# A change to a kernel

A Trainium2 kernel in raw Bass. Each change is traced through the code before it is run; then its result is given, and at the end why.

## The inputs

From the reference program:

~~~python
D_MODEL = 1024
BATCH = 1
SEQ = 512
DEPTH = 1
CHUNK = 64
POOL_WIDTH = D_MODEL // 2
POOL_GROUPS = 4
POOL_GROUP_DIM = POOL_WIDTH // POOL_GROUPS
POOL_WINDOWS = (2, 4, 8, 16)
CONV_WIDTH = D_MODEL // 2
CONV_K = 31
D_FF = 4 * D_MODEL
IN_COLS = POOL_WIDTH + 2 * CONV_WIDTH + 2 * D_MODEL
EPS = 1e-6
NSA_HEADS = 8
NSA_KV_GROUPS = 2
NSA_HPG = NSA_HEADS // NSA_KV_GROUPS
NSA_HEAD_DIM = 64
N_NSA_BRANCH = 3
CMP_LEN = 32
CMP_STRIDE = 16
CMP_HIDDEN = 128
SLC_LEN = 64
SLC_TOPK = 16
WINDOW = 512
Q_BLOCK = 128
FORCE_SCORE = 1.0e4
GLA_HEADS = 4
GLA_DK = 64
GLA_DV = 128
GLA_GATE_RANK = 16
GLA_GATE_TAU = 16.0
GLA_CHUNK = 64
ROPE_THETA = 500000.0
ROPE_DIM = NSA_HEAD_DIM // 4
D_FF_2 = (8 * D_MODEL + 3 * 256 - 1) // (3 * 256) * 256
NEG_INF = -1e30
NSA_Q_COLS = NSA_HEADS * NSA_HEAD_DIM
NSA_KV_COLS = N_NSA_BRANCH * 2 * NSA_KV_GROUPS * NSA_HEAD_DIM
NSA_GATE_COLS = NSA_HEADS * N_NSA_BRANCH
GLA_QK_COLS = GLA_HEADS * GLA_DK
GLA_V_COLS = GLA_HEADS * GLA_DV
def setup_inputs(seed=0):
    out = dict(first_inputs(seed))
    for name, value in second_inputs(seed + 1).items():
        if name != "x":
            out[name + "_2"] = value
    return out
def setup_inputs(seed=0):
    import zlib
    import numpy as np
    out = dict(_drawn_inputs(seed))
    spreads = {}
    factors = {'conv_b': 2.851,
     'conv_ln_b': 5.95,
     'norm_mix_2': 6.48,
     'cmp_pe_k_2': 8.0,
     'cmp_pe_v_2': 38.038,
     'cmp_k_w1_2': 3.97,
     'cmp_k_w2_2': 4.038,
     'gla_gate_b_2': 5.708,
     'gla_norm_2': 8.0,
     'norm_ffn_2': 17.057}
    for name, (base, spread) in spreads.items():
        noise = np.random.default_rng([zlib.crc32(name.encode()), seed]).standard_normal(out[name].shape)
        drawn = base * np.exp(spread * noise) if base else spread * noise
        out[name] = jnp.asarray(drawn.astype(out[name].dtype))
    for name, factor in factors.items():
        out[name] = (out[name] * factor).astype(out[name].dtype)
    return out
~~~

## The kernel

This version passes the check below. Parts that the changes do not touch are left out, as marked.

~~~python
import numpy as np
import concourse.bass as bass
from concourse import mybir
from contextlib import ExitStack
P = 128
T = 512
D = 1024
KT = D // P
TT = T // P
POOL_G = 4
CONV_K = 31
CONV_C = 512
CC = CONV_C // P
EPS = 1e-6
SLAB = 256
HEADS, HD = 8, 64
N_CMP = 31
GLA_H, GLA_DK, GLA_DV = 4, 64, 128
SLC_LEN, SLC_TOPK, WINDOW = 64, 16, 512
assert T <= SLC_LEN * SLC_TOPK and T <= WINDOW
LEVELS = 7
KB = 1024
C2_Q, C2_KV, C2_GATE, C2_QG, C2_KG, C2_VG, C2_LR, C2_RG, C2_MG = 0, 512, 1280, 1304, 1560, 1816, 2328, 2344, 2856
ROWS = [("norm_mix_pre", 8), ("pool_scale", 4), ("conv_b", 4), ("conv_ln_g", 4), ("conv_ln_b", 4),
# ... lines 25 to 32 left out
N_ROWS = _at
class Count:
    def __init__(self, sem):
        self.sem, self.n, self.extra = sem, 0, 0
    def inc(self, ins):
        self.n += 1
        ins.then_inc(self.sem, 1)
    def wait(self, eng, back=0):
        eng.wait_ge(self.sem, self.n - back + self.extra)
    def enter(self, i, per):
        self.extra, self.start, self.per = i * per, self.n, per
    def leave(self, times):
        assert self.n - self.start == self.per, (self.n - self.start, self.per)
        self.n, self.extra = self.start + self.per * times, 0
# ... lines 47 to 78 left out
def build(nc, a, out):
    f32, f32r, bf16 = mybir.dt.float32, mybir.dt.float32r, mybir.dt.bfloat16
    ALU, ACT, AX = mybir.AluOpType, mybir.ActivationFunctionType, mybir.AxisListType
    ADD, SUB, MUL, MAX = ALU.add, ALU.subtract, ALU.mult, ALU.max
    def at(name, shape, dt, kb):
        return nc.alloc_sbuf_tensor_at(name, [P] + shape, dt, offset=16512 + int(kb * KB))
    def f(ap):
        return ap.bitcast(f32)
    XT = at("x_T", [KT, T], f32, 0)
    HHI, HLO = at("h_hi", [KT, T], f32r, 16), at("h_lo", [KT, T], f32r, 32)
    RING = 2
    RAW = [at(f"w_raw{i}", [KT, SLAB], f32, 48 + 8 * i) for i in range(RING)]
    WHI = [at(f"w_hi{i}", [KT, SLAB], f32r, 64 + 8 * i) for i in range(RING)]
    WLO = [at(f"w_lo{i}", [KT, SLAB], f32r, 80 + 8 * i) for i in range(RING)]
    CB = 96
    IDENT = at("ident", [P], f32, CB)
    INV = {n: at(f"inv{n}", [P], f32, CB + 0.5 * (1 + j)) for j, n in enumerate((1024, 512, 128))}
    PV, CW = at("param_cols", [P], f32, CB + 2), at("conv_cols", [P], f32, CB + 2.5)
    RECIP = at("recip", [POOL_G, 16], f32, CB + 3)
    EPSB = at("eps", [1], f32, CB + 3.25)
    TMP16 = at("pool_head", [16], f32, CB + 3.375)
    ROT = at("rot", [P], f32, CB + 3.5)
    CAUS32, CAUSB = at("causal32", [P], f32, CB + 4), at("causal", [P], bf16, CB + 4.5)
    IDENTB = at("ident_b", [P], bf16, CB + 4.75)
    CMPM32, CMPMB = at("cmp_mask32", [TT, 32], f32, CB + 5), at("cmp_mask", [TT, 32], bf16, CB + 5.5)
    ROWS_T, CROWS_T = at("param_rows", [P], f32, CB + 6), at("conv_rows", [P], f32, CB + 6.5)
    W2G = at("gla_w2", [GLA_H * GLA_DK], f32, CB + 7)
    SB = 105
    SQ = [at(f"sq{i}", [T], f32, SB + 2 * i) for i in range(2)]
    HS = [at(f"h_now{i}", [T], f32, SB + 4 + 2 * i) for i in range(2)]
    SQA, RS, RSTD = (at(n, [T], f32, SB + 8 + 2 * j) for j, n in enumerate(("sq_sum", "root", "rstd")))
    R1 = 119.5
    GT = at("gate_tanh", [2 * KT, T], f32, R1)
    XTOK = at("x_tok", [TT, D], f32, R1)
    XSQ = at("x_tok_squares", [D], f32, R1 + 16)
    DIAG = at("rstd_diagonals", [TT, P], f32, R1 + 20)
    SUM4, ROOT4 = at("x_square_sums", [TT], f32, R1 + 22), at("x_rms", [TT], f32, R1 + 22.125)
    VP = at("v_padded", [CC, 30 + T], f32, R1 + 32)
    CV = at("conv_out", [CC, T], f32, R1 + 40.5)
    PHI, PLO = at("pool_hi", [POOL_G, T], f32r, R1 + 48.5), at("pool_lo", [POOL_G, T], f32r, R1 + 56.5)
    CHI, CLO = at("conv_hi", [CC, T], f32r, R1 + 64.5), at("conv_lo", [CC, T], f32r, R1 + 72.5)
    PLD = at("pooled", [POOL_G, T], f32, R1 + 64.5)
    UP = [at(f"u_padded{i}", [16 + T], f32, R1 + (72.5, 84.5)[i]) for i in range(2)]
    S2 = [at(f"window_sum{i}", [16 + T], f32, R1 + 74.75 + 2.25 * i) for i in range(2)]
    POOLW = at("pool_w_sb", [POOL_G, P], f32, R1 + 82)
    SG = [at(f"glu_tanh{i}", [T], f32, SB + 4 + 2 * i) for i in range(2)]
    Y = at("y_T", [KT, T], f32, R1 + 66)
    HN = at("h_T", [KT, T], f32, R1 + 66)
    FHI = [at(f"f_hi{i}", [KT, T], f32r, R1 + 32 * i) for i in range(2)]
    FLO = [at(f"f_lo{i}", [KT, T], f32r, R1 + 16 + 32 * i) for i in range(2)]
    RL = [at(f"relu{i}", [T], f32, SB + 4 + 2 * i) for i in range(2)]
    FF = [at(f"f_now{i}", [T], f32, SB + 2 * i) for i in range(2)]
    G = [nc.alloc_psum_tensor(f"gemm{i}", [P, T], f32) for i in range(4)]
    M = [nc.alloc_psum_tensor(f"misc{i}", [P, T], f32) for i in range(4)]
    ctx = ExitStack()
    sems = {}
    def S(name):
        if name not in sems:
            sems[name] = ctx.enter_context(nc.semaphore(name))
        return sems[name]
    raw_ready = [S(f"raw_ready{i}") for i in range(RING)]
    evac = [S(f"evacuated{i}") for i in range(4)]
    PH, s_at, b_at = {}, 0, 0
# ... lines 142 to 146 left out
        PH[name] = (s_at, n, b_at, bps)
        s_at, b_at = s_at + n, b_at + n * bps
    N_SLABS = s_at
    BLOCKS_BEFORE = []
    for s0, n, b0, bps in PH.values():
        BLOCKS_BEFORE += [b0 + j * bps for j in range(n)]
    BLOCKS_BEFORE.append(b_at)
    PIECES = [4 if PH["nsa"][0] + 3 <= s < PH["nsa"][0] + 5 else 2 for s in range(N_SLABS)]
    def raw_full(s):
        return raw_ready[s % RING], 16 * sum(PIECES[s % RING:s + 1:RING])
    def wide(t):
        return t[:].rearrange("p k c -> p (k c)").rearrange("p (k c) -> p k c", c=2 * SLAB)
    def evac_at(m, i=0, per=0):
        return evac[m % 4], m // 4 + 2 + i * (per // 4)
    def part(t, s):
        if s == PH["small"][0]:
            return t[:, :, 0:P]
        return t[:, 0:6, :] if s >= PH["fdown2"][0] else t[:]
    def col(name, j=0, h=False):
        return PV[:, ROW0[name] + j:ROW0[name] + j + 1]
    def tiles(ap):
        return ap.rearrange("(k p) c -> p k c", p=P)
# ... lines 169 to 172 left out
    CONST_DMAS = 5
    ONEB, GTH, GATES = at("one", [1], f32, CB + 8), at("gate_tanh_small", [TT, 24], f32, CB + 8.125), at("gates", [TT, 24], f32, CB + 8.5)
    EL = at("gla_chunk_decay", [2, TT], f32, CB + 8.875)
    W1 = [at(f"cmp_w1_{i}", [16, P], f32, R1 + 8 * i) for i in range(2)]
    A = at("gla_attn", [GLA_H, T], f32, R1 + 16)
    OSB = at("gla_out", [GLA_H, T], f32, R1 + 16)
    RG = at("gla_gate", [GLA_H, T], f32, R1 + 24)
    QG, KG = at("q_gla", [2, T], f32, R1 + 32), at("k_gla", [2, T], f32, R1 + 36)
    VG = at("v_gla", [TT, GLA_H, GLA_DV], f32, R1 + 40)
    CUM, SMALL = at("log_decay", [2, T], f32, R1 + 48), at("lr_and_gates", [T], f32, R1 + 52)
    LEVM = at("level_masks", [LEVELS + 1, P], mybir.dt.uint8, R1 + 54)
    LEV32 = at("level_masks32", [LEVELS + 1, P], f32, R1 + 55)
    QL, KL = at("q_level", [2, T], f32, R1 + 55), at("k_level", [2, T], f32, R1 + 59)
    RESET = at("chunk_start", [T], f32, R1 + 59)
    RS4 = at("gla_roots", [T], f32, R1 + 55)
    ONE32 = at("one_32nd", [P], f32, CB + 6.5)
    ST = at("gla_state", [2, 3, GLA_DV], f32, R1 + 63)
    KTOK = at("k_tokens", [TT, GLA_H * GLA_DK], f32, SB + 4)
    VS = [at(f"v_stage{i}", [T], f32, SB + 10 + 2 * i) for i in range(2)]
    QR, QT = at("q_raw", [4, T], f32, R1 + 66), at("q_rope", [4, T], f32, R1 + 32)
    KR, VT = at("k_rope", [2, T], f32, R1 + 74), at("v_tokens", [2, TT, P], f32, R1 + 78)
    RAWC = at("kv_cmp_raw", [2, T], f32, R1 + 82)
    COS, SIN = at("cos", [T], f32, SB + 8), at("sin", [T], f32, R1 + 86)
    OBHI, OBLO = at("ob_hi", [4, T], f32r, R1 + 40), at("ob_lo", [4, T], f32r, R1 + 48)
    Z = at("cmp_windows", [4, T + 32], f32, R1 + 56)
    OA = at("oa_tokens", [TT, HEADS * HD], f32, R1 + 56)
    VBD = at("v_cmp_blocks", [2, 4 * HD], f32, R1 + 82)
    W2 = [at(f"cmp_w2_{i}", [HD], f32, CB + 6 + 0.25 * i) for i in range(2)]
    HX = [at(f"cmp_hidden{i}", [2 * 32], f32, R1 + 64.5 + 0.25 * i) for i in range(2)]
    HT = [at(f"cmp_tanh{i}", [2 * 32], f32, R1 + 65 + 0.25 * i) for i in range(2)]
    HB = at("cmp_bias", [2], f32, R1 + 65.5)
    KC = at("k_cmp", [32], f32, R1 + 65.625)
    KNOW = at("k_now", [T], f32, R1 + 84)
    PC, PCT = at("p_cmp", [TT, HEADS, 32], f32, SB), at("p_cmp_T", [2 * TT, P], f32, SB + 4)
    PB = [at(f"probs{i}", [2, T], f32, SB + 4 * i) for i in range(2)]
    PT = [at(f"probs_T{i}", [T], f32, SB + 8 + 2 * i) for i in range(2)]
    OTMP = at("o_scaled", [T], f32, SB + 12)
    MXC, SMC, FC = (at(n, [TT * HEADS], f32, R1 + 86 + 0.125 * j) for j, n in enumerate(("cmp_max", "cmp_sum", "cmp_factor")))
    NM = [at(f"row_max{i}", [2], f32, R1 + 86.5 + 0.0625 * i) for i in range(2)]
    NG = [at(f"neg_max{i}", [2], f32, R1 + 86.625 + 0.0625 * i) for i in range(2)]
    SUM = [at(f"row_sum{i}", [HEADS], f32, R1 + 86.75 + 0.0625 * i) for i in range(2)]
    FS = at("o_factor", [HEADS], f32, R1 + 86.875)
    OAHI, OALO = at("oa_hi", [4, T], f32r, R1 + 66), at("oa_lo", [4, T], f32r, R1 + 32)
    FG = [at(f"ffn_now{i}", [T], f32, R1 + 82 + 2 * i) for i in range(2)]
    OTK = at("out_tokens", [TT, D], f32, R1)
    read = [S(f"misc_read{i}") for i in range(4)]
    H2, F2 = 7 * KT, 4 * KT
    @block.sync
    def _(sp):
        for t in range(TT):
            sp.dma_start(XTOK[:, t, :], a["x"][0, t * P:(t + 1) * P, :]).then_inc(S(f"x_loaded{t}"), 16)
        def load(s, pieces):
            assert len(pieces) == PIECES[s]
            if s >= RING:
                sp.wait_ge(S("lo_done"), s - 1)
            for dst, src in pieces:
                sp.dma_start(dst, src).then_inc(raw_ready[s % RING], 16)
        def halves(s, w, k0, c0, kts=KT):
            h, raw = kts // 2, RAW[s % RING]
            return [(raw[:, 0:h, :], w[:, k0:k0 + h, c0:c0 + SLAB]),
                    (raw[:, h:kts, :], w[:, k0 + h:k0 + kts, c0:c0 + SLAB])]
        def run(name, w, k0=0, c0=0, kts=KT):
            s0, n = PH[name][0:2]
            for j in range(n):
                load(s0 + j, halves(s0 + j, w, k0, c0 + SLAB * j, kts))
# ... lines 238 to 256 left out
        s0 = PH["small"][0]
# ... lines 258 to 271 left out
        s0 = PH["branch2"][0]
# ... lines 273 to 275 left out
                          (raw[:, 4:8, :], w_ub[:, :, SLAB * j:SLAB * (j + 1)])])
        run("wout", tiles(a["w_out_2"][0]))
        w_g, w_u, w_d = (tiles(a[n][0]) for n in ("w_ffn_gate_2", "w_ffn_up_2", "w_ffn_down_2"))
        def gate_up(name, c0):
            s0, n = PH[name][0:2]
            for i in range(n // 2):
                for j, w in enumerate((w_g, w_u)):
                    load(s0 + j + 2 * i, halves(s0 + j + 2 * i, w, 0, c0 + SLAB * i))
        gate_up("fup0", 0)
        gate_up("fup1", 1024)
        run("fdown0", w_d)
        gate_up("fup2", 2048)
        run("fdown1", w_d, k0=KT)
        run("fdown2", w_d, k0=2 * KT, kts=6)
        for k in range(KT):
            sp.wait_ge(S("out_ready"), k + 1)
            sp.dma_start(out[0].rearrange("(t p) c -> p t c", p=P)[:, :, k * P:(k + 1) * P],
                         OTK[:, :, k * P:(k + 1) * P]).then_inc(S("stored"), 16)
        sp.wait_ge(S("stored"), 16 * KT)
    @block.tensor
    def _(pe):
        squares = Count(S("sq_used"))
        def gemm(s, m, kts, col0, hi, lo, ready=None):
            pe.wait_ge(evac[m % 4], m // 4 + 1)
            bank, first = G[m % 4], True
            for n, kt in enumerate(kts):
                if ready:
                    ready(n)
                for w, x in ((WHI, hi), (WHI, lo), (WLO, hi)):
                    last = n == len(kts) - 1 and w is WLO
                    mm = nc.tensor.matmul(bank[:], w[s % RING][:, kt, col0:col0 + P], x(n), start=first, stop=last)
                    first = False
            mm.then_inc(S("block_full"), 1)
        def slab(s, hi, lo, kts=range(KT), ready=None):
            pe.wait_ge(S("lo_done"), s + 1)
            for b in range(2):
                gemm(s, BLOCKS_BEFORE[s] + b, kts, P * b, hi, lo, ready if b == 0 else None)
        def h(t):
            return lambda n: t[:, n, :]
        def h_ready(base):
            return lambda n: pe.wait_ge(S("hlo_ready"), base + n + 1)
        def first_slab(s, blocks, hi_base, lo_base):
# ... lines 318 to 327 left out
            for b in range(blocks):
# ... lines 329 to 332 left out
                mm.then_inc(S("block_full"), 1)
        def run(name, hi, lo, kts=range(KT), ready=None, lo_slab=0, slabs=None, new_h=None):
            s0, n, _, _ = PH[name]
            n = slabs or n
            for s in range(s0 + lo_slab, s0 + lo_slab + n):
                if new_h and s == s0 + lo_slab:
                    first_slab(s, 2, *new_h)
                else:
                    slab(s, hi, lo, kts, ready)
        def mean_of_tiles(width, count, bank, ready_sem, base, done_sem, src=None):
            for k in range(count):
                if ready_sem:
                    pe.wait_ge(ready_sem, base + k + 1)
                x = src[:, k, :] if src is not None else SQ[k % 2][:]
                mm = nc.tensor.matmul(bank[:], INV[width][:], x, start=k == 0, stop=k == count - 1)
                if k < count - 1:
                    squares.inc(mm)
            mm.then_inc(done_sem, 1)
        def mean_of_sum(n, last):
            pe.wait_ge(S("sq_added"), KT * (n + 1))
            nc.tensor.matmul(M[0][:], INV[1024][:], SQA[:], start=True, stop=False)
            pe.wait_ge(*last)
            nc.tensor.matmul(M[0][:], INV[1024][:], SQ[1][:], start=False, stop=True).then_inc(S("mean_ready"), 1)
        pe.wait_ge(S("rows_loaded"), 48)
        nc.tensor.transpose(M[1][:, 0:N_ROWS], ROWS_T[0:N_ROWS, :], IDENT[0:N_ROWS, 0:N_ROWS]).then_inc(S("rows_transposed"), 1)
# ... lines 358 to 369 left out
        nc.tensor.matmul(M[0][:], INV[D][:], DIAG[:].rearrange("p t n -> p (t n)"), start=True, stop=True).then_inc(S("mean_ready"), 1)
# ... lines 371 to 377 left out
        def half_depth(name, j, hi, lo):
            s0, _, b0, _ = PH[name]
            pe.wait_ge(S("lo_done"), s0 + j + 1)
            for b in range(4):
                m = b0 + 4 * j + b
                pe.wait_ge(evac[m % 4], m // 4 + 1)
                for k in range(4):
                    for n, (w, x) in enumerate(((WHI, hi), (WHI, lo), (WLO, hi))):
                        mm = nc.tensor.matmul(G[m % 4][:], wide(w[(s0 + j) % RING])[:, k, P * b:P * b + P], x[:, k, :],
                                              start=k == 0 and n == 0, stop=k == 3 and n == 2)
                mm.then_inc(S("block_full"), 1)
# ... lines 389 to 411 left out
        def take(b):
            if misc[b].n or misc[b].extra:
                misc[b].wait(pe)
            misc[b].n += 1
            return M[b]
        hlo = H2
        s0, _, m0, _ = PH["small"]
        def plain(j):
            s = s0 + j
            slab(s, h(HHI), h(HLO))
# ... lines 422 to 432 left out
        def to_tokens(src, bank, sem):
            for t in range(TT):
                mm = nc.tensor.transpose(bank[:, t * P:(t + 1) * P], src[:, t * P:(t + 1) * P], IDENT[:])
            mm.then_inc(S(sem), 1)
        def v_head(hd):
            pe.wait_ge(*evac_at(BLOCKS_BEFORE[s0 + 3] + hd))
            to_tokens(VS[hd % 2], take(hd), "v_T")
# ... lines 440 to 460 left out
        def half(j, b):
            s = s0 + j
            m = BLOCKS_BEFORE[s] + b
            if b == 0:
                pe.wait_ge(S("lo_done"), s + 1)
            gemm(s, m, range(KT), P * b, h(HHI), h(HLO))
        def v_branch(i):
            pe.wait_ge(*evac_at(BLOCKS_BEFORE[s0 + 7] + 3 + 2 * i))
            to_tokens(VS[i], take(0), "vb_T")
        def gate_block(x):
            half(12 + x // 2, x % 2)
# ... lines 472 to 540 left out
        bank = take(0)
# ... lines 542 to 545 left out
        bank = take(1)
# ... lines 547 to 592 left out
        def scores(step, g):
            t, q = step // 4, step % 4
            bank, w = take(g), t * P
            qs = QT[64 * g:64 * g + 64, q, w:w + P]
            nc.tensor.matmul(bank[:, w:w + P], IDENTB[:], CAUSB[:], start=True, stop=False)
            if t:
                nc.tensor.matmul(bank[:, 0:w], qs, KNOW[64 * g:64 * g + 64, 0:w], start=False, stop=False)
            nc.tensor.matmul(bank[:, w:w + P], qs, KNOW[64 * g:64 * g + 64, w:w + P], start=False, stop=True).then_inc(S("scores_full"), 1)
        def transpose_probs(step, g):
            t, q = step // 4, step % 4
            misc[g].wait(pe)
            bank = take(2)
            for kb in range(t + 1):
                mm = nc.tensor.transpose(bank[:, kb * P:(kb + 1) * P], PB[q % 2][:, g, kb * P:(kb + 1) * P], IDENT[:])
            mm.then_inc(S("probs_T_full"), 1)
        def values(i, step, g):
            t, q = step // 4, step % 4
            hd = 4 * g + q
            for kb in range(t + 1):
                mm = nc.tensor.matmul(M[3][:, hd * HD:(hd + 1) * HD], PT[g][:, kb * P:(kb + 1) * P],
                                      VT[:, i, kb, g * 64:g * 64 + 64], start=kb == 0, stop=kb == t)
            mm.then_inc(S("pv_done"), 1)
# ... lines 615 to 641 left out
        s0, _, b0, _ = PH["branch2"]
        for k in range(4):
            misc[k].wait(pe)
        for j in range(4):
            pe.wait_ge(S("lo_done"), s0 + j + 1)
            for b in range(4):
                hi, lo = ((OAHI, OALO), (OBHI, OBLO))[b % 2]
                gemm(s0 + j, b0 + 4 * j + b, range(4 * (b % 2), 4 * (b % 2) + 4), P * (b // 2), h(hi), h(lo))
        run("wout", h(HHI), h(HLO), ready=h_ready(H2 + KT))
        mean_of_sum(2, (S("ysq_ready"), 2 * KT))
        fbase = H2 + 3 * KT
        run("fup0", h(HHI), h(HLO), new_h=(5 * KT, H2 + 2 * KT))
        run("fup1", h(HHI), h(HLO))
        run("fdown0", h(FHI[0]), h(FLO[0]), ready=h_ready(fbase))
        run("fup2", h(HHI), h(HLO))
        run("fdown1", h(FHI[1]), h(FLO[1]), ready=h_ready(fbase + KT))
        run("fdown2", h(FHI[0]), h(FLO[0]), kts=range(6), ready=h_ready(fbase + 2 * KT))
        mean_of_sum(3, (S("ysq_ready"), 3 * KT))
        for k in range(KT):
            pe.wait_ge(S("hs_ready"), 4 * KT + k + 1)
            if k >= 4:
                pe.wait_ge(S("out_ready"), k - 3)
            bank = M[k % 4]
            for t in range(TT):
                mm = nc.tensor.transpose(bank[:, t * P:(t + 1) * P], HS[k % 2][:, t * P:(t + 1) * P], IDENT[:])
            mm.then_inc(S("out_T"), 1)
    @block.scalar
    def _(act):
        for dst, src in [(IDENT[:], a["c_ident"]), (ROWS_T[0:N_ROWS, :], a["rows"]),
                         (CROWS_T[0:CONV_K * CC, :], a["conv_w"][0].rearrange("k (c p) -> (k c) p", p=P))]:
            act.dma_start(dst, src).then_inc(S("rows_loaded"), 16)
        for dst, src in [(RECIP[:], a["c_recip"].rearrange("p (g n) -> p g n", n=16)),
                         (ROT[:], a["c_rot"]), (CAUS32[:], a["c_causal"]),
                         (CMPM32[:], a["c_cmp_mask"].rearrange("p (t n) -> p t n", n=32)),
                         (W2G[0:16, :], a["gla_gate_w2_2"][0])]:
            act.dma_start(dst, src).then_inc(S("consts_loaded"), 16)
        act.dma_start(POOLW[:], a["pool_w"][0].rearrange("g c d -> c g d")).then_inc(S("pool_w_loaded"), 16)
        root = Count(S("root_ready"))
        def split_hi(s):
            if s < N_SLABS:
                act.wait_ge(*raw_full(s))
                if s >= RING:
                    act.wait_ge(S("block_full"), BLOCKS_BEFORE[s - 1])
                nc.scalar.activation(part(WHI[s % RING], s), part(RAW[s % RING], s), ACT.Copy).then_inc(S("hi_done"), 1)
        def full(m, i=0, per=0):
            act.wait_ge(S("block_full"), m + 1 + i * per)
        def squares(used, x_base):
            for k in range(KT):
                act.wait_ge(S("x_ready"), x_base + k + 1)
                if k >= 2:
                    act.wait_ge(S("sq_used"), used + k - 1)
                nc.scalar.activation(SQ[k % 2][:], XT[:, k, :], ACT.Square).then_inc(S("sq_ready"), 1)
        def take_root(bank, sem, value):
            act.wait_ge(sem, value)
            root.inc(nc.scalar.activation(RS[:], bank[:], ACT.Sqrt, bias=EPSB[:]))
        def h_hi(base):
            for k in range(KT):
                act.wait_ge(S("hs_ready"), base + k + 1)
                nc.scalar.activation(HHI[:, k, :], HN[:, k, :], ACT.Copy).then_inc(S("hhi_ready"), 1)
        def run(name, evacuate, lo_slab=0, slabs=None):
            s0, n, b0, bps = PH[name]
            n = slabs or n
            s0, b0 = s0 + lo_slab, b0 + lo_slab * bps
            for i in range(n // 2):
                for j in range(2):
                    split_hi(s0 + 2 * i + j + 1)
                    for b in range(bps):
                        evacuate(bps * j + b, b0 + bps * j + b, i)
# ... lines 710 to 717 left out
        for k in range(4):
            act.wait_ge(S("x_transposed"), k + 1)
            nc.scalar.activation(XT[:, k, :], G[k][:], ACT.Copy).then_inc(evac[k], 1)
        split_hi(0)
        h_hi(0)
        def merge_gate(j, m, i):
            full(m, i, 4)
            nc.scalar.activation(GT[:, j + (m - j - 12) + 4 * i, :], G[m % 4][:], ACT.Tanh, scale=0.5).then_inc(evac[m % 4], 1)
        for c in range(CC):
            split_hi(c + 1)
            m = 2 * c + 1
            full(m)
            if c >= 2:
                act.wait_ge(*evac_at(m - 5))
            nc.scalar.activation(SG[c % 2][:], G[m % 4][:], ACT.Tanh, scale=0.5).then_inc(evac[m % 4], 1)
        for j in range(2):
            split_hi(CC + j + 1)
# ... lines 735 to 743 left out
        def last_gates(s):
            for m in (2 * s, 2 * s + 1):
                full(m)
                nc.scalar.activation(GT[:, m - 12, :], G[m % 4][:], ACT.Tanh, scale=0.5).then_inc(evac[m % 4], 1)
# ... lines 748 to 780 left out
        def copy_square(name):
            def evacuate(j, m, i):
                full(m, i, 4)
                nc.scalar.activation(Y[:, j + 4 * i, :], G[m % 4][:], ACT.Copy).then_inc(S("y_ready"), 1)
                act.wait_ge(S("sq_added"), max(j, 1) + 4 * i)
                nc.scalar.activation(SQ[j % 2][:], G[m % 4][:], ACT.Square).then_inc(evac[m % 4], 1)
            return evacuate
# ... lines 788 to 792 left out
        def up_evac(ch):
            def evacuate(j, m, i):
                full(m, i, 4)
                r = ch * KT + j + 4 * i
                act.wait_ge(*evac_at(m - 2, i, 4))
                nc.scalar.activation(RL[j % 2][:], G[m % 4][:], ACT.Relu).then_inc(S("relu_ready"), 1)
                act.wait_ge(*evac_at(m, i, 4))
                nc.scalar.activation(FHI[ch % 2][:, j + 4 * i, :], FF[j % 2][:], ACT.Copy).then_inc(S("fhi_ready"), 1)
            return evacuate
        def nothing(j, m, i):
            pass
        def first_copy(j, m, i):
            full(m, i, 4)
            nc.scalar.activation(Y[:, j + 4 * i, :], G[m % 4][:], ACT.Copy).then_inc(evac[m % 4], 1)
        def last_square(base):
            def evacuate(j, m, i):
                act.wait_ge(*evac_at(m, i, 4))
                act.wait_ge(S("sq_added"), base + max(j, 1) + 4 * i)
                nc.scalar.activation(SQ[j % 2][:], Y[:, j + 4 * i, :], ACT.Square).then_inc(S("ysq_ready"), 1)
            return evacuate
# ... lines 813 to 824 left out
        s0, _, m0, _ = PH["small"]
        A_, same = nc.scalar.activation, Count(S("scalar_step"))
        def split(j):
            split_hi(s0 + j)
        def copy_out(m, dst, func=ACT.Copy, **kw):
            full(m)
            A_(dst, G[m % 4][:], func, **kw).then_inc(evac[m % 4], 1)
# ... lines 832 to 855 left out
        def v_out(hd):
            act.wait_ge(S("v_T"), hd + 1)
            A_(VG[:, :, hd, :], M[hd][:].rearrange("p (c d) -> p c d", d=P), ACT.Copy).then_inc(read[hd], 1)
# ... lines 859 to 863 left out
        def r_out(hd):
            full(m0 + 9 + hd)
            A_(RG[:, hd, :], G[(m0 + 9 + hd) % 4][:], ACT.Tanh, scale=0.5).then_inc(S("r_tanh"), 1)
# ... lines 867 to 873 left out
        def level(l):
            for j in range(2):
                act.wait_ge(S("dd_ready"), 2 * l + j + 1)
                same.inc(A_(HS[j][:], HS[j][:], ACT.Abs))
                same.wait(act)
                if l:
                    act.wait_ge(S("ql_ready"), 2 * l - 1 + j)
                    act.wait_ge(S("kl_ready"), 2 * l - 1 + j)
                A_(SQ[j][:], HS[j][:], ACT.Exp, scale=-1.0 / 16).then_inc(S("decay_ready"), 1)
# ... lines 883 to 907 left out
        def q_out(k):
            copy_out(mk + k, dests[k], scale=HD ** -0.5)
        def gate_out(x):
            m = BLOCKS_BEFORE[s0 + 12] + x
            copy_out(m, GT[:, KT + x, :], ACT.Tanh, scale=0.5)
# ... lines 913 to 951 left out
        for p in range(2):
            act.wait_ge(S("probs_T_full"), 2 * (p + 1))
            A_(PCT[:, 4 * p:4 * p + 4, :], M[p][:].rearrange("p (c d) -> p c d", d=P), ACT.Copy).then_inc(read[p], 1)
        gate_out(6)
        gate_out(7)
        sM, _, mM, _ = PH["merge_a"]
        act.wait_ge(S("ropes_ready"), 2)
        act.wait_ge(S("windows_a"), 4)
        A_(KNOW[:], KR[:, 0, :], ACT.Copy).then_inc(S("keys_moved"), 1)
        for i in range(2):
            def a_out(bl):
                m = mM + bl
                full(m, i, 4)
                A_(GT[:, bl + 4 * i, :], G[m % 4][:], ACT.Tanh, scale=0.5).then_inc(evac[m % 4], 1)
            for step in range(4 * TT):
                t, q = step // 4, step % 4
# ... lines 968 to 977 left out
            act.wait_ge(S("keys_moved"), 1 + i)
            A_(KNOW[:], KR[:, 1, :], ACT.Copy).then_inc(S("keys_moved"), 1)
            a_out(3)
        for k in range(4):
            act.wait_ge(S("oa_T"), k + 1)
            A_(OAHI[:, k, :], M[k][:], ACT.Copy).then_inc(S("oa_hi_ready"), 1)
        s0 = PH["branch2"][0]
        for k in range(KT):
            if k % 2 == 0:
                split_hi(s0 + k // 2 + 1)
            act.wait_ge(S("merged_ready"), KT + k + 1)
            A_(HHI[:, k, :], HS[k % 2][:], ACT.Copy, scale=0.5).then_inc(S("hhi_ready"), 1)
        def x_square(base):
            def evacuate(j, m, i):
                act.wait_ge(*evac_at(m, i, 4))
                act.wait_ge(S("sq_added"), base + max(j, 1) + 4 * i)
                A_(SQ[j % 2][:], XT[:, j + 4 * i, :], ACT.Square).then_inc(S("ysq_ready"), 1)
            return evacuate
        run("wout", x_square(2 * KT))
        take_root(M[0], S("mean_ready"), 6)
        h_hi(3 * KT)
        def gate_up(name, ch):
            s0, n, b0, _ = PH[name]
            for i in range(n // 2):
                for j in range(2):
                    split_hi(s0 + j + 1 + 2 * i)
                    for b in range(2):
                        m = b0 + 2 * j + b
                        if j == 0:
                            full(m, i, 4)
                            A_(SQ[b][:], G[m % 4][:], ACT.Tanh, scale=0.5).then_inc(S("ffn_tanh"), 1)
                        else:
                            act.wait_ge(*evac_at(m, i, 4))
                            A_(FHI[ch % 2][:, b + 2 * i, :], FG[b][:], ACT.Copy, scale=0.5).then_inc(S("fhi_ready"), 1)
        gate_up("fup0", 0)
        gate_up("fup1", 1)
        run("fdown0", nothing)
        gate_up("fup2", 2)
        run("fdown1", nothing)
        s0, _, b0, _ = PH["fdown2"]
        last = x_square(3 * KT)
        for j in range(4):
            if j < 3:
                split_hi(s0 + j + 1)
            for b in range(2):
                last(2 * j + b, b0 + 2 * j + b, 0)
        take_root(M[0], S("mean_ready"), 7)
        for k in range(KT):
            act.wait_ge(S("out_T"), k + 1)
            A_(OTK[:, :, k * P:(k + 1) * P], M[k % 4][:].rearrange("p (t d) -> p t d", d=P), ACT.Copy).then_inc(S("out_ready"), 1)
    @block.vector
    def _(dve):
        V = nc.vector
        V.memset(EPSB[:], EPS).then_inc(S("eps_ready"), 1)
        for n in (128, 512):
            V.memset(INV[n][:], 1.0 / n)
        V.memset(INV[1024][:], 1.0 / 1024).then_inc(S("inv_ready"), 1)
        rstd = Count(S("rstd_ready"))
        step = Count(S("vector_step"))
        def split_lo(s):
            if s < N_SLABS:
                dve.wait_ge(S("hi_done"), s + 1)
                V.tensor_tensor(part(WLO[s % RING], s), part(RAW[s % RING], s), f(part(WHI[s % RING], s)), SUB).then_inc(S("lo_done"), 1)
        def full(m, i=0, per=0):
            dve.wait_ge(S("block_full"), m + 1 + i * per)
        def invert(root_at, used=None):
            dve.wait_ge(S("root_ready"), root_at)
            if used:
                dve.wait_ge(*used)
            rstd.inc(V.reciprocal(RSTD[:], RS[:]))
            rstd.wait(dve)
        def h_lo(base, gain, hi_base=None):
            hi_base = base if hi_base is None else hi_base
            for k in range(KT):
                V.scalar_tensor_tensor(HN[:, k, :], XT[:, k, :], col(gain, k), RSTD[:], MUL, MUL).then_inc(S("hs_ready"), 1)
            for k in range(KT):
                dve.wait_ge(S("hhi_ready"), hi_base + k + 1)
                V.tensor_tensor(HLO[:, k, :], HN[:, k, :], f(HHI[:, k, :]), SUB).then_inc(S("hlo_ready"), 1)
        def residual(gain):
            for k in range(KT):
                V.scalar_tensor_tensor(Y[:, k, :], Y[:, k, :], col(gain, k), RSTD[:], MUL, MUL).then_inc(S("y_scaled"), 1)
                if k:
                    dve.wait_ge(S("y_scaled"), scaled[0] + k)
                    V.tensor_tensor(XT[:, k - 1, :], XT[:, k - 1, :], Y[:, k - 1, :], ADD).then_inc(S("x_ready"), 1)
            dve.wait_ge(S("y_scaled"), scaled[0] + KT)
            V.tensor_tensor(XT[:, KT - 1, :], XT[:, KT - 1, :], Y[:, KT - 1, :], ADD).then_inc(S("x_ready"), 1)
            scaled[0] += KT
        scaled = [0]
        def run(name, evacuate, lo_slab=0, slabs=None):
            s0, n, b0, bps = PH[name]
            n = slabs or n
            s0, b0 = s0 + lo_slab, b0 + lo_slab * bps
            for i in range(n // 2):
                for j in range(2):
                    split_lo(s0 + j + 1 + 2 * i)
                    for b in range(bps):
                        evacuate(bps * j + b, b0 + bps * j + b, i)
        dve.wait_ge(S("rows_transposed"), 2)
        V.tensor_copy(PV[:, 0:N_ROWS], M[1][:, 0:N_ROWS]).then_inc(S("cols_ready"), 1)
        V.tensor_scalar(CW[:, 0:CONV_K * CC], M[2][:, 0:CONV_K * CC], 0.5, None, MUL).then_inc(S("cols_ready"), 1)
        for k in range(4, KT):
            dve.wait_ge(S("x_transposed"), k + 1)
            V.tensor_copy(XT[:, k, :], M[k - 4][:]).then_inc(S("x_upper"), 1)
        dve.wait_ge(S("root_ready"), 1)
        dve.wait_ge(S("rows_loaded"), 48)
        step.inc(V.reciprocal(ROOT4[:], ROOT4[:]))
        step.wait(dve)
        V.scalar_tensor_tensor(DIAG[:], IDENT[:].unsqueeze(1).broadcast_to([P, TT, P]), float(D),
                               ROOT4[:].unsqueeze(2).broadcast_to([P, TT, P]), MUL, MUL).then_inc(S("diagonals_ready"), 1)
        split_lo(0)
        dve.wait_ge(S("mean_ready"), 1)
        rstd.inc(V.tensor_copy(RSTD[:], M[0][:]))
        rstd.wait(dve)
# ... lines 1091 to 1120 left out
        def glu(c):
            m = 2 * c
            dve.wait_ge(*evac_at(m + 1))
            V.scalar_tensor_tensor(VP[:, c, 30:30 + T], SG[c % 2][:], 1.0, G[m % 4][:], ADD, MUL).then_inc(evac[m % 4], 1)
        def pooled(g):
            dve.wait_ge(S("window_summed"), g + 1)
            total, u, w = S2[g % 2], UP[g % 2], 2 << g
            V.scalar_tensor_tensor(PLD[:, g, 16:T], total[:, 32:16 + T], 1.0 / w, u[:, 32:16 + T], MUL, SUB)
            if g:
                dve.wait_ge(S("pooled_ready"), g)
            step.inc(V.tensor_tensor(TMP16[:], total[:, 16:32], RECIP[:, g, :], MUL))
            step.wait(dve)
            V.tensor_tensor(PLD[:, g, 0:16], TMP16[:], u[:, 16:32], SUB).then_inc(S("pooled_ready"), 1)
# ... lines 1134 to 1173 left out
        def gated(name, k, side):
            m = PH[name][2] + k
            full(m)
            gt = GT[:, k + KT * side, :]
            V.scalar_tensor_tensor(gt, gt, 1.0, G[m % 4][:], ADD, MUL).then_inc(evac[m % 4], 1)
# ... lines 1179 to 1202 left out
        def merged_lo(k):
            dve.wait_ge(S("hhi_ready"), KT + k + 1)
            V.scalar_tensor_tensor(HLO[:, k, :], HS[k % 2][:], 0.5, f(HHI[:, k, :]), MUL, SUB).then_inc(S("hlo_ready"), 1)
# ... lines 1206 to 1228 left out
        def nothing(j, m, i):
            pass
# ... lines 1231 to 1236 left out
        def up_evac(ch):
            def evacuate(j, m, i):
                r = ch * KT + j + 4 * i
                dve.wait_ge(S("relu_ready"), r + 1)
                dve.wait_ge(S("hlo_ready"), 3 * KT + r)
                V.tensor_tensor(FF[j % 2][:], RL[j % 2][:], G[m % 4][:], MUL).then_inc(evac[m % 4], 1)
                dve.wait_ge(S("fhi_ready"), r + 1)
                V.tensor_tensor(FLO[ch % 2][:, j + 4 * i, :], FF[j % 2][:], f(FHI[ch % 2][:, j + 4 * i, :]), SUB).then_inc(S("hlo_ready"), 1)
            return evacuate
        def add_block(j, m, i):
            full(m, i, 4)
            y = Y[:, j + 4 * i, :]
            V.tensor_tensor(y, y, G[m % 4][:], ADD).then_inc(evac[m % 4], 1)
# ... lines 1250 to 1262 left out
        s0, _, m0, _ = PH["small"]
        def split(j):
            split_lo(s0 + j)
        def chunks(ap, n=P):
            return ap.rearrange("p (c n) -> p c n", n=n)
# ... lines 1268 to 1283 left out
        def r_gate(hd):
            m = m0 + 9 + hd
            dve.wait_ge(S("r_tanh"), hd + 1)
            V.scalar_tensor_tensor(RG[:, hd, :], RG[:, hd, :], 1.0, G[m % 4][:], ADD, MUL).then_inc(evac[m % 4], 1)
# ... lines 1288 to 1292 left out
        def distance(l):
            n = P >> l if l < LEVELS else P
            at_ = n // 2 - 1 if l < LEVELS else P - 1
            for j in range(2):
                dve.wait_ge(S("cum_ready"), 2)
                if l:
                    dve.wait_ge(S("decay_ready"), 2 * l - 1 + j)
                c = chunks(CUM[:, j, :], n)
                V.tensor_tensor(chunks(HS[j][:], n), c, c[:, :, at_:at_ + 1].broadcast_to([P, T // n, n]), SUB).then_inc(S("dd_ready"), 1)
        def decayed_q(l):
            for j in range(2):
                dve.wait_ge(S("decay_ready"), 2 * l + j + 1)
                if l:
                    dve.wait_ge(S("level_full"), 4 * l)
                V.tensor_tensor(QL[:, j, :], QG[:, j, :], SQ[j][:], MUL).then_inc(S("ql_ready"), 1)
        def pick(l):
            for hd in range(GLA_H):
                dve.wait_ge(S("level_full"), 4 * l + hd + 1)
                V.copy_predicated(chunks(A[:, hd, :]), LEVM[:, l:l + 1, :].broadcast_to([P, TT, P]), chunks(M[hd][:])).then_inc(read[hd], 1)
# ... lines 1312 to 1411 left out
        for i in range(2):
            def row_max(s, g):
                q = s % 4
                dve.wait_ge(S("scores_full"), 2 * s + g + 1 + 32 * i)
                step.inc(V.reduce_max(NM[q % 2][:, g:g + 1], M[g][:, 0:(s // 4 + 1) * P], AX.X))
                step.wait(dve)
                V.tensor_scalar(NG[q % 2][:, g:g + 1], NM[q % 2][:, g:g + 1], -1.0, None, MUL).then_inc(S("neg_ready"), 1)
            row_max(0, 0)
            row_max(0, 1)
            for s in range(4 * TT):
# ... lines 1422 to 1435 left out
                V.tensor_tensor(chunks(OTMP[:], HD), chunks(M[3][:], HD),
                                FS[:].unsqueeze(2).broadcast_to([P, HEADS, HD]), MUL).then_inc(read[3], 1)
        for k in range(4):
            dve.wait_ge(S("oa_hi_ready"), k + 1)
            V.tensor_tensor(OALO[:, k, :], M[k][:], f(OAHI[:, k, :]), SUB).then_inc(read[k], 1)
        merge("branch2", 4 * KT, 0.5)
        def add_to_x(j, m, i):
            full(m, i, 4)
            x = XT[:, j + 4 * i, :]
            V.tensor_tensor(x, x, G[m % 4][:], ADD).then_inc(evac[m % 4], 1)
# ... lines 1446 to 1449 left out
        def gate_up(name, ch):
            s0, n, b0, _ = PH[name]
            for i in range(n // 2):
                for j in range(2):
                    split_lo(s0 + j + 1 + 2 * i)
                    for b in range(2):
                        m = b0 + 2 * j + b
                        if j == 0:
                            dve.wait_ge(S("ffn_tanh"), KT * ch + b + 1 + 2 * i)
                            dve.wait_ge(*evac_at(m - 2, i, 4))
                            V.scalar_tensor_tensor(HS[b][:], SQ[b][:], 1.0, G[m % 4][:], ADD, MUL).then_inc(evac[m % 4], 1)
                        else:
                            k = KT * ch + b
                            full(m, i, 4)
                            dve.wait_ge(*evac_at(m - 2, i, 4))
                            dve.wait_ge(S("hlo_ready"), fbase + k - 1 + 2 * i)
                            V.tensor_tensor(FG[b][:], HS[b][:], G[m % 4][:], MUL).then_inc(evac[m % 4], 1)
                            dve.wait_ge(S("fhi_ready"), F2 + k + 1 + 2 * i)
                            V.scalar_tensor_tensor(FLO[ch % 2][:, b + 2 * i, :], FG[b][:], 0.5,
                                                   f(FHI[ch % 2][:, b + 2 * i, :]), MUL, SUB).then_inc(S("hlo_ready"), 1)
        gate_up("fup0", 0)
        gate_up("fup1", 1)
        run("fdown0", add_to_x)
        gate_up("fup2", 2)
        run("fdown1", add_to_x)
        s0, _, b0, _ = PH["fdown2"]
        for j in range(4):
            if j < 3:
                split_lo(s0 + j + 1)
            for b in range(2):
                add_to_x(2 * j + b, b0 + 2 * j + b, 0)
        invert(8, (S("hs_ready"), 4 * KT))
        for k in range(KT):
            if k >= 2:
                dve.wait_ge(S("out_T"), k - 1)
            V.scalar_tensor_tensor(HS[k % 2][:], XT[:, k, :], col("norm_final_2", k), RSTD[:], MUL, MUL).then_inc(S("hs_ready"), 1)
    @block.gpsimd
    def _(pool):
        Q = nc.gpsimd
        Q.memset(VP[:, :, 0:30], 0.0).then_inc(S("pads_ready"), 1)
        gstep = Count(S("gpsimd_step"))
        def window_sum(g):
            pool.wait_ge(*evac_at(2 * CC + g))
            src = UP[g % 2]
            for l in range(g + 1):
                sh, lo = 1 << l, (2 << l) - 1
                dst = S2[l % 2]
                if l:
                    gstep.wait(pool)
                elif g:
                    pool.wait_ge(S("pooled_ready"), g)
# ... lines 1501 to 1503 left out
                else:
                    ins.then_inc(S("window_summed"), 1)
                src = dst
        pool.wait_ge(S("hlo_ready"), KT)
# ... lines 1508 to 1511 left out
        def merge_sum(name, base, lo_base):
            s0, n, b0, bps = PH[name]
            for i in range(n // 2):
                for k in range(4):
                    m = b0 + 2 * k + 1
                    pool.wait_ge(*evac_at(m, i, 8))
                    pool.wait_ge(*evac_at(m - 1, i, 8))
                    pool.wait_ge(S("hlo_ready"), lo_base + k - 1 + 4 * i)
                    Q.tensor_tensor(HS[k % 2][:], GT[:, k + 4 * i, :], GT[:, KT + k + 4 * i, :], ADD).then_inc(S("merged_ready"), 1)
        for k in range(KT):
            pool.wait_ge(*evac_at(PH["pool_out"][2] + k))
            pool.wait_ge(*evac_at(PH["conv_out"][2] + k))
            if k >= 2:
                pool.wait_ge(S("hlo_ready"), KT + k - 1)
            Q.tensor_tensor(HS[k % 2][:], GT[:, k, :], GT[:, KT + k, :], ADD).then_inc(S("merged_ready"), 1)
        def add_squares(n, mean_at, ready):
            pool.wait_ge(S("mean_ready"), mean_at)
            Q.memset(SQA[:], 0.0).then_inc(S("sq_added"), 1)
            for j in range(KT - 1):
                pool.wait_ge(*ready(j))
                pool.wait_ge(S("sq_added"), KT * n + 1 + j)
                Q.tensor_tensor(SQA[:], SQA[:], SQ[j % 2][:], ADD).then_inc(S("sq_added"), 1)
        b0 = PH["wo"][2]
        add_squares(0, 1, lambda j: evac_at(b0 + j))
# ... lines 1536 to 1545 left out
        Q.memset(A[:], 0.0).then_inc(S("attn_zero"), 1)
        pool.wait_ge(S("mean_ready"), 5)
        pool.dma_start(COS[:], a["c_cos"]).then_inc(S("rope_loaded"), 16)
        def decayed_k(l, at_):
            for j in range(2):
                pool.wait_ge(S("decay_ready"), at_ + j + 1)
                if l:
                    pool.wait_ge(S("level_full"), 4 * l)
                Q.tensor_tensor(KL[:, j, :], KG[:, j, :], SQ[j][:], MUL).then_inc(S("kl_ready"), 1)
# ... lines 1555 to 1588 left out
_CONSTS = constants()
_OUT = (1, T, D)
def kernel(**inputs):
# ... lines 1592 to 1599 left out
    for name, v in arrays.items():
        aps[name] = nc.dram_tensor(f"in_{name}", v.shape, _mybir.dt.from_np(v.dtype), kind="ExternalInput").ap()
    out = nc.dram_tensor("out", _OUT, _mybir.dt.float32, kind="ExternalOutput").ap()
# ... lines 1603 to 1606 left out
~~~

## The check

Each version is built for the chip and then run in the instruction-level simulator with its race detector on. The run must end, and the outputs must be finite and agree with the reference within bounds. A version can fail by a data race, a semaphore race, a deadlock, NaN or inf, wrong values, a read of memory that it has not written, or a refusal by the build. The simulator fills memory that was never written with NaN and refuses most reads of bytes that still belong to an earlier tile. The race detector takes semaphore waits and drains, with what follows from them, as order. Queue order serves between TensorE's matmuls and transposes, except in the row-tile case below; on another engine it does not order a compute instruction's write after an earlier compute instruction's read, whatever the distance. It also counts as data races, when nothing orders them, two engines on one PSUM bank and 32-partition quadrant, reads included; two matmuls from different row tiles of one tiling mode into one bank and quadrant; and two Pool instructions in which different Q7 cores both read or both write the same 16 partitions, the cores being counted from each operand's start partition. A wait on an engine's compute instruction covers its earlier compute instructions. Most reads of SBUF or PSUM bytes last written under another tensor's name are refused, padding included.

## Change 1, to the kernel above

~~~diff
--- before.py
+++ after.py
@@ -215,7 +215,11 @@
     OAHI, OALO = at("oa_hi", [4, T], f32r, R1 + 66), at("oa_lo", [4, T], f32r, R1 + 32)
     FG = [at(f"ffn_now{i}", [T], f32, R1 + 82 + 2 * i) for i in range(2)]
     OTK = at("out_tokens", [TT, D], f32, R1)
+    XG = at("x_gained", [KT, T], f32, 16)
+    ROOT_TOK, RSTD_TOK = at("out_root", [TT], f32, SB + 12), at("out_rstd", [TT], f32, SB + 12.5)
+    OUT_BANKS = M[0:3] + [G[(PH["fdown2"][2] + k) % 4] for k in (7, 4, 5, 6)] + M[0:1]
     read = [S(f"misc_read{i}") for i in range(4)]
+    DVE_TILES, ACT_TILES = (0, 2, 4, 6, 7), (1, 3, 5)
     H2, F2 = 7 * KT, 4 * KT
     @block.sync
     def _(sp):
@@ -288,7 +292,10 @@
         run("fdown1", w_d, k0=KT)
         run("fdown2", w_d, k0=2 * KT, kts=6)
         for k in range(KT):
-            sp.wait_ge(S("out_ready"), k + 1)
+            if k in DVE_TILES:
+                sp.wait_ge(S("out_ready"), DVE_TILES.index(k) + 1)
+            else:
+                sp.wait_ge(S("odd_out_ready"), ACT_TILES.index(k) + 1)
             sp.dma_start(out[0].rearrange("(t p) c -> p t c", p=P)[:, :, k * P:(k + 1) * P],
                          OTK[:, :, k * P:(k + 1) * P]).then_inc(S("stored"), 16)
         sp.wait_ge(S("stored"), 16 * KT)
@@ -656,15 +663,27 @@
         run("fup2", h(HHI), h(HLO))
         run("fdown1", h(FHI[1]), h(FLO[1]), ready=h_ready(fbase + KT))
         run("fdown2", h(FHI[0]), h(FLO[0]), kts=range(6), ready=h_ready(fbase + 2 * KT))
-        mean_of_sum(3, (S("ysq_ready"), 3 * KT))
-        for k in range(KT):
-            pe.wait_ge(S("hs_ready"), 4 * KT + k + 1)
-            if k >= 4:
-                pe.wait_ge(S("out_ready"), k - 3)
-            bank = M[k % 4]
+        def out_tile(k):
+            pe.wait_ge(S("x_gained"), k + 1)
             for t in range(TT):
-                mm = nc.tensor.transpose(bank[:, t * P:(t + 1) * P], HS[k % 2][:, t * P:(t + 1) * P], IDENT[:])
+                mm = nc.tensor.transpose(OUT_BANKS[k][:, t * P:(t + 1) * P], XG[:, k, t * P:(t + 1) * P], IDENT[:])
             mm.then_inc(S("out_T"), 1)
+        b0 = PH["fdown2"][2]
+        pe.wait_ge(S("sq_added"), 4 * KT)
+        for t in range(TT):
+            nc.tensor.matmul(M[3][:, t:t + 1], SQA[:, t * P:(t + 1) * P], INV[1024][:, 0:1], start=t == 0, stop=False)
+        out_tile(0)
+        out_tile(1)
+        pe.wait_ge(S("ysq_ready"), 3 * KT)
+        for t in range(TT):
+            mm = nc.tensor.matmul(M[3][:, t:t + 1], SQ[1][:, t * P:(t + 1) * P], INV[1024][:, 0:1], start=False, stop=t == TT - 1)
+        mm.then_inc(S("mean_ready"), 1)
+        out_tile(2)
+        pe.wait_ge(*evac_at(b0 + KT - 1))
+        for k in range(3, 7):
+            out_tile(k)
+        pe.wait_ge(S("out_ready"), 1)
+        out_tile(7)
     @block.scalar
     def _(act):
         for dst, src in [(IDENT[:], a["c_ident"]), (ROWS_T[0:N_ROWS, :], a["rows"]),
@@ -1016,15 +1035,22 @@
         run("fdown1", nothing)
         s0, _, b0, _ = PH["fdown2"]
         last = x_square(3 * KT)
-        for j in range(4):
-            if j < 3:
-                split_hi(s0 + j + 1)
-            for b in range(2):
-                last(2 * j + b, b0 + 2 * j + b, 0)
-        take_root(M[0], S("mean_ready"), 7)
         for k in range(KT):
+            if k % 2 == 0:
+                split_hi(s0 + k // 2 + 1)
+            if k == KT - 1:
+                A_(TMP16[:, 0:1], EPSB[:], ACT.Sqrt)
+            last(k, b0 + k, 0)
+            if k < KT - 1:
+                A_(XG[:, k, :], XT[:, k, :], ACT.Copy, scale=col("norm_final_2", k)).then_inc(S("x_gained"), 1)
+        act.wait_ge(S("mean_ready"), 7)
+        A_(ROOT_TOK[:], M[3][:, 0:TT], ACT.Sqrt, bias=EPSB[:]).then_inc(S("out_rooted"), 1)
+        act.wait_ge(S("out_inverted"), 1)
+        for k in ACT_TILES:
             act.wait_ge(S("out_T"), k + 1)
-            A_(OTK[:, :, k * P:(k + 1) * P], M[k % 4][:].rearrange("p (t d) -> p t d", d=P), ACT.Copy).then_inc(S("out_ready"), 1)
+            for t in range(TT):
+                ins = A_(OTK[:, t, k * P:(k + 1) * P], OUT_BANKS[k][:, t * P:(t + 1) * P], ACT.Copy, scale=RSTD_TOK[:, t:t + 1])
+            ins.then_inc(S("odd_out_ready"), 1)
     @block.vector
     def _(dve):
         V = nc.vector
@@ -1478,11 +1504,16 @@
                 split_lo(s0 + j + 1)
             for b in range(2):
                 add_to_x(2 * j + b, b0 + 2 * j + b, 0)
-        invert(8, (S("hs_ready"), 4 * KT))
-        for k in range(KT):
-            if k >= 2:
-                dve.wait_ge(S("out_T"), k - 1)
-            V.scalar_tensor_tensor(HS[k % 2][:], XT[:, k, :], col("norm_final_2", k), RSTD[:], MUL, MUL).then_inc(S("hs_ready"), 1)
+        dve.wait_ge(*evac_at(b0 + KT - 1))
+        dve.wait_ge(S("x_gained"), KT - 1)
+        V.tensor_scalar(XG[:, KT - 1, :], XT[:, KT - 1, :], col("norm_final_2", KT - 1), None, MUL).then_inc(S("x_gained"), 1)
+        dve.wait_ge(S("out_rooted"), 1)
+        V.reciprocal(RSTD_TOK[:], ROOT_TOK[:]).then_inc(S("out_inverted"), 1)
+        dve.wait_ge(S("out_inverted"), 1)
+        for k in DVE_TILES:
+            dve.wait_ge(S("out_T"), k + 1)
+            V.tensor_tensor(OTK[:, :, k * P:(k + 1) * P], OUT_BANKS[k][:].rearrange("p (t d) -> p t d", d=P),
+                            RSTD_TOK[:].unsqueeze(2).broadcast_to([P, TT, P]), MUL).then_inc(S("out_ready"), 1)
     @block.gpsimd
     def _(pool):
         Q = nc.gpsimd
~~~

### Trace

1. Hunks in order.
 - Allocations: XG (16 KiB at kb 16), ROOT_TOK at SB+12, RSTD_TOK at SB+12.5, OUT_BANKS (eight entries over M and G), DVE_TILES and ACT_TILES.
 - sync: the store waits split over `out_ready` and `odd_out_ready`.
 - tensor: `mean_of_sum(3, ...)` becomes N=1 matmuls into M[3]; the transposes read XG.
 - scalar: the fdown2 loop is rewritten, with a Sqrt into TMP16, XG writes, a root into ROOT_TOK and three scaled evacuations.
 - vector: XG tile 7, a reciprocal and five scaled evacuations; `invert(8, ...)` goes.

2. OUT_BANKS. Its length is 3+4+1 = 8. Tiles 0,1,2 take M[0],M[1],M[2]; tiles 3,4,5,6 take the G banks of blocks b0+7, b0+4, b0+5, b0+6; tile 7 takes M[0]. Four consecutive block numbers mod 4 are distinct whatever b0 is. M[3] holds only the mean. PH is filled before this line, so the lookup works.

3. XG lies on HHI (kb 16 to 32). Can a late reader of HHI still be running? The last printed tensor-engine user is `run("fup2", h(HHI), h(HLO))`. ACT writes XG[:,0] after `last(0, ...)`, which waits `evac_at(b0)`. That evacuation follows `block_full` of the first fdown2 block, and matmuls complete in program order, so fup2 has finished. DVE's reads of HHI precede that DVE add. The same waits cover XG[:,7], written by DVE after `evac_at(b0 + KT - 1)` and `x_gained` >= 7. Every tile of XG is written under its own name before `out_tile(k)` reads it.

4. `x_gained` counts. ACT makes increments 1 to 7 for k=0..6. DVE waits for 7 and then makes 8. PE waits k+1: 1, 4 in the middle, 8 at the end. No two increments can swap, so each threshold means its own tile.

5. The ACT loop. k=0 gives split_hi(s0+1), k=2 gives s0+2, k=4 gives s0+3, k=6 gives s0+4. The old code stopped at s0+3. fdown2 is the last phase that is loaded and has four slabs, so s0+4 equals N_SLABS and `if s < N_SLABS` skips it. The square at k=7 waits `sq_added` >= 24+7 = 31: the memset is 25, and the adds j=0..5 reach 31, the sixth releasing SQ[1]. The XT copy at k reads after the DVE add of tile k, by the same evac wait.

6. The dummy `A_(TMP16[:, 0:1], EPSB[:], ACT.Sqrt)`. TMP16 was last read by DVE in `pooled`, long before the DVE adds that ACT has waited on. EPSB was written at the start and has served earlier roots. Nobody reads TMP16 afterwards.

7. Is a Copy with a `[P,1]` scale legal? The Trainium skill's ScalarE page gives scale as an immediate or a `[128,1]` per-partition pointer operand. PV's columns and RSTD_TOK's columns are fp32 `[P,1]` in SBUF, so both forms fit it.

8. The mean. `M[3][:, t:t+1]` receives SQA's token block t, transposed, times the 1/1024 column: [128 tokens, 1]. start is true only at t=0. The PSUM page of the Trainium skill says such a matmul clears the bits of the whole bank on the written quadrants, so t=1..3 meet clear bits and overwrite. The second round, all start=False, finds the bits set and adds SQ[1]. Transposes in between go to M[0] and M[1], other banks, so the bits stay. SQA holds tiles 0..6 when `sq_added` reaches 32; SQ[1] holds tile 7 when `ysq_ready` reaches 24. The sum is complete. The Pool call for n=3 is left out; its old consumers waited on these same values.

9. Is M[3] free? Its last printed reader is the DVE line for OALO, which increments `read[3]`, and PE ran `misc[k].wait(pe)` for all four before branch2. M[1] and M[2] are covered alike. M[0] was read by ACT's root for `mean_ready` 6; PE waits `x_gained` >= 1, an ACT increment far behind that read.

10. The G banks. PE waits `evac_at(b0 + KT - 1)` alone before tiles 3 to 6. That is the last of the DVE adds, and a wait on it covers the earlier adds of blocks 4, 5 and 6. ACT reads no G bank in fdown2, because `x_square` reads XT. No collision arises.

11. Reuse of M[0]. Tile 7 waits `out_ready` >= 1. Only DVE increments it now, first for tile 0, which is the M[0] reader. DVE reads tile 7 at `out_T` >= 8. ACT reads M[1] and the banks of b0+7 and b0+5; DVE reads M[0], M[2] and the banks of b0+4 and b0+6. The sets are disjoint.

12. A cycle? PE reaches `mean_ready` 7 after out_tile(0), out_tile(1), `ysq_ready` 24; these need ACT's loop and DVE's adds, neither of which waits on the root. ACT then raises `out_rooted`, DVE `out_inverted`, DVE tile 0 raises `out_ready`, and PE does tile 7. DVE's XG[:,7] comes before its wait on `out_rooted`. The chain is acyclic.

13. ROOT_TOK and RSTD_TOK lie inside old RSTD (SB+12). RSTD's last readers are DVE instructions before the FFN adds. ACT writes ROOT_TOK after evac waits, and DVE writes RSTD_TOK after `out_rooted`, which follows those same adds. DVE waits `out_inverted` before reading its own reciprocal, and ACT waits on it too.

14. OTK lies on FHI[0]. PE's last reads end before the last fdown2 `block_full`. DVE's own earlier reads of FHI[0] need more than queue order; its wait on `out_inverted`, its own increment, covers them, and ACT waits on it as well.

15. Operands and values. The DVE product has one PSUM input and one broadcast SBUF input, as with FS. Token p of block t gets x·gain transposed, times rstd[p,t]: the same normalisation. The ACT writes give four instructions per tile with the increment on the last, which covers the others.

16. Store waits for k=0..7: out 1, odd 1, out 2, odd 2, out 3, odd 3, out 4, out 5. They match the orders of both engines. The removed increments of `hs_ready` past 4·KT and the eighth `root_ready` have no remaining printed waiter.

17. Weighing: no fault was found. The riskiest access is the second-round accumulation in M[3] after one start in the bank, closed by `start=t == 0` and the per-bank clearing. The next is XG over HHI, closed by `act.wait_ge(*evac_at(m, i, 4))`. The forecast is a pass, with small doubt over left-out parts and builder details.

Verdict before the run: it passes the check (chance of passing: 88 in 100).

### Result

The version passed the check. It also gave the right result on a Trainium2 chip.

## Why change 1 passed

A near version deadlocked:

~~~text
DeadlockException: Deadlock detected!
simulate(): machine quiescent with 31 timeline(s) still parked — deadlock:
  Core 0: PE is stuck at I-8089 (Matmult, kernel.py:679): ysq_ready (Sem141) is 24 and must be >= 32. Everything found on
~~~

From that version to this one:

~~~diff
--- before.py
+++ after.py
@@ -675,5 +675,5 @@
         out_tile(0)
         out_tile(1)
-        pe.wait_ge(S("ysq_ready"), 4 * KT)
+        pe.wait_ge(S("ysq_ready"), 3 * KT)
         for t in range(TT):
             mm = nc.tensor.matmul(M[3][:, t:t + 1], SQ[1][:, t * P:(t + 1) * P], INV[1024][:, 0:1], start=False, stop=t == TT - 1)
~~~

The place most easily broken is the final mean, which is added to M[3] in two rounds. The second round reads SQ[1], so it must wait until the eighth square of fdown2 is there. The line that does this is `pe.wait_ge(S("ysq_ready"), 3 * KT)`. By the code, `last_square`, `x_square(2 * KT)` and `x_square(3 * KT)` each raise `ysq_ready` eight times, 24 in all. The value 24 therefore means that the last square is written, and nothing raises it further.

The near version asked for `4 * KT`, which is 32. Its message says the same: PE is parked at the Matmult with `ysq_ready` at 24, "must be >= 32". Then `mean_ready` likely never reaches 7, so ACT never raises `out_rooted`, DVE never raises `out_inverted`, and the evacuations and stores wait behind them.

The deciding rule comes from code and message: a threshold may not exceed the increments that exist. Apart from that, one `start=t == 0` serves four columns, because a `first_mm` matmul clears the whole bank's bits over the written quadrants (PSUM skill page). The second round uses start=False and adds. Tile 7 reuses M[0] only after `out_ready` >= 1, which tile 0's DVE reader raises.

The trace in hindsight. The forecast was right. Steps 8 and 12 decided it: step 8 ties `ysq_ready` 24 to tile 7's square in SQ[1], and step 12 follows the chain from there to `mean_ready` 7 and finds no cycle. The near version fails at exactly that value. Recounted: 31 for the square at k=7, 32 for SQA complete, 24 for `ysq_ready`, five DVE and three ACT tiles. Step 8 leaned on the left-out Pool call for n=3, and step 16 speaks only of printed waiters; the pass settles both for the simulator. The correct run on the chip also fits the bank-clearing claim of step 8.

To carry over. When a reduction's final wait is rewritten by hand in place of a helper call, add up every increment of that semaphore over the whole kernel. Check that the threshold equals the count after the needed write and can be reached.
